# A change to a kernel

A Trainium2 kernel in raw Bass. Each change is traced through the code before it is run; then its result is given, and at the end why.

## The inputs

From the reference program:

~~~python
D_MODEL = 1024
BATCH = 1
SEQ = 256
DEPTH = 2
N_A = DEPTH // 2
N_B = DEPTH - N_A
GLA_HEADS = 4
GLA_QK = D_MODEL // 2
GLA_V = D_MODEL
GLA_HEAD_K = GLA_QK // GLA_HEADS
GLA_HEAD_V = GLA_V // GLA_HEADS
GATE_RANK = 16
GATE_TAU = 16.0
GLA_CHUNK = 64
GLA_IN = 2 * GLA_QK + 2 * GLA_V + GATE_RANK
SB_HEADS = 16
SB_HEAD_DIM = D_MODEL // SB_HEADS
BLOCK_Q = 128
D_FF = 4 * D_MODEL
DEEPNORM_ALPHA = (2.0 * DEPTH) ** 0.25
DEEPNORM_BETA = (8.0 * DEPTH) ** -0.25
LN_EPS = 1e-5
RMS_EPS = 1e-6
HEAD_DIM = 64
N_FOX_HEADS = D_MODEL // (2 * HEAD_DIM)
N_RET_HEADS = D_MODEL // (2 * HEAD_DIM)
FOX_WIDTH = N_FOX_HEADS * HEAD_DIM
RET_WIDTH = N_RET_HEADS * HEAD_DIM
MIX_WIDTH = FOX_WIDTH + RET_WIDTH
D_FF_2 = -(-8 * D_MODEL // (3 * 128)) * 128
CONV_WIDTH = 3
PLE_DIM = 256
Q_BLOCK = 128
RET_CHUNK = 128
ROPE_BASE = 10000.0
NORM_EPS = 1e-6
GN_EPS = 1e-5
IN_SIZES = (FOX_WIDTH, FOX_WIDTH, FOX_WIDTH, N_FOX_HEADS, RET_WIDTH, RET_WIDTH, RET_WIDTH, RET_WIDTH)
def setup_inputs(seed=0):
    out = dict(first_inputs(seed))
    for name, value in second_inputs(seed + 1).items():
        if name != "x":
            out[name + "_2"] = value
    return out
def setup_inputs(seed=0):
    import zlib
    import numpy as np
    out = dict(_drawn_inputs(seed))
    spreads = {}
    factors = {'gla_b_a': 4.48,
     'gla_norm_g': 8.0,
     'forget_bias_2': 25.52,
     'conv_b_2': 8.0,
     'ple_norm_w_2': 5.037}
    for name, (base, spread) in spreads.items():
        noise = np.random.default_rng([zlib.crc32(name.encode()), seed]).standard_normal(out[name].shape)
        drawn = base * np.exp(spread * noise) if base else spread * noise
        out[name] = __import__('jax').numpy.asarray(drawn.astype(out[name].dtype))
    for name, factor in factors.items():
        out[name] = (out[name] * factor).astype(out[name].dtype)
    return out
~~~

## The kernel

This version passes the check below. Parts that the changes do not touch are left out, as marked.

~~~python
import concourse.bass as bass
from concourse import mybir
from contextlib import ExitStack
import numpy as np
S = 256
D = 1024
NT = D // 128
FF = 4096
FF2 = 2816
DEPTH = 2
CW = 2048
N_UP = FF // 256
N_FF = FF2 // 256
FT = FF2 // 128
ALPHA = (2.0 * DEPTH) ** 0.25
LN_EPS, RMS_EPS = 1e-5, 1e-6
GN_EPS = LN_EPS
GLA_H, SB_H, FOX_H, RET_H = 4, 16, 8, 8
GLA_SCALE = 128 ** -0.5
C_GLA_IN = 0
C_GLA_O = C_GLA_IN + 12
C_MLP = [C_GLA_O + 4, 0]
# ... lines 23 to 27 left out
C_IN = [C_B2 + PER_B2 * n for n in range(DEPTH)]
C_OUT = [c + 14 for c in C_IN]
C_FFN = [c + 18 for c in C_IN]
# ... lines 31 to 33 left out
RAW, SPLIT = 6, 3
AHEAD = 2
FREE = dict(gla_in=0, mlp0=12, sb_in=12 + N_UP, mlp1=24 + N_UP, in0=24 + 2 * N_UP, in1=38 + 2 * N_UP)
ZERO = dict(mlp0=0, mlp1=1, ffn0=2, ffn1=3)
H_OF = {1: 0, 2: 4, 3: 8, 5: 12, 7: 16, 11: 18}
# ... lines 39 to 43 left out
def build_program(nc, xT, wstream, wa1, wa2, wf, fbias, pT, params, consts, decay, out):
# ... lines 45 to 47 left out
    with ctx:
        def sb(name, shape, dt=f32):
            return ctx.enter_context(nc.sbuf_tensor(name, shape, dt))
        def sem(name):
            return ctx.enter_context(nc.semaphore(name))
        raw = sb("raw", [128, RAW, CW])
        whi = sb("whi", [128, SPLIT, CW], f32r)
        wlo = sb("wlo", [128, SPLIT, CW], f32r)
        hT = sb("hT", [128, NT, S])
        xhi = sb("xhi", [128, NT, S], f32r)
        xlo = sb("xlo", [128, NT, S], f32r)
        y = sb("y", [128, NT, S])
        sq = sb("sq", [128, NT, S])
        qT = sb("qT", [128, NT, S])
        kT = sb("kT", [128, NT, S])
        v = sb("v", [128, 2, D])
        gT = sb("gT", [128, NT, S])
# ... lines 65 to 79 left out
        def par(name, i):
            return pv[:, PV[name] + i:PV[name] + i + 1]
        ident, blk, tri, neg, perm = (const(n, 128) for n in ("ident", "blk", "tri", "neg", "perm"))
        ones = const("ones", 128)
# ... lines 84 to 87 left out
        yf, sqf, qf, kf, gf = (flat(t) for t in (y, sq, qT, kT, gT))
        rs = misc[:, 2048:3072]
        rs1 = misc[:, 2048:2304]
        dec = misc[:, 0:2048].rearrange("p (h s) -> p h s", h=RET_H)
        def wide(ap, n):
            return ap.unsqueeze(1).to_broadcast([ap.shape[0], n, ap.shape[1]])
        def pair(t, j):
            return t[:, 2 * j:2 * j + 2, :]
        def two(ap):
            return ap.rearrange("p (t s) -> p t s", t=2)
        acc = ctx.enter_context(nc.psum_tensor("acc", [128, NT, S], f32))
        ring = ctx.enter_context(nc.psum_tensor("ring", [128, 4, 512], f32))
        def bank(i):
            return ring[:, i, :]
        def acc_bank(i):
            return acc[:, 2 * i:2 * i + 2, :].rearrange("p t s -> p (t s)")
        def in_bank(j):
            return j if j < 4 else j % 2
        raw_in = [sem(f"raw_in{i}") for i in range(RAW)]
        hi_made, lo_made = sem("hi_made"), sem("lo_made")
        chunk_used = sem("chunk_used")
        gemm_free = sem("gemm_free")
        const_in, x_in, par_in, dec_in, p_in = (sem(n) for n in ("const_in", "x_in", "par_in", "dec_in", "p_in"))
        out_made, out_in = sem("out_made"), sem("out_in")
        acc_zero, acc_done, out_done = sem("acc_zero"), sem("acc_done"), sem("out_done")
        xh_made, x_made, h_made = sem("xh_made"), sem("x_made"), sem("h_made")
        y_made, mean_done, yc_made = sem("y_made"), sem("mean_done"), sem("yc_made")
        sq_made, var_done, rs_made = (sem(n) for n in ("sq_made", "var_done", "rs_made"))
        hid_sq, hid_hi, hid_lo = sem("hid_sq"), sem("hid_hi"), sem("hid_lo")
        a_copied, conv_step, conv_made, gelu_made = (sem(n) for n in ("a_copied", "conv_step", "conv_made", "gelu_made"))
# ... lines 118 to 124 stand in the diff
         g_ud, g_st, g_od, g_sq, g_var, g_rs) = (sem("gla_" + n) for n in (
             "a1_done", "a1_copied", "gate_done", "ln", "cum", "exp", "kend", "dec", "attd", "attc", "attm",
             "ktd", "ktc", "ud", "st", "od", "sq", "var", "rs"))
        s_z, s_ln, s_sp, s_L, s_lw, s_w, s_wm, s_o = (sem("sb_" + n) for n in ("z", "ln", "sp", "L", "lw", "w", "wm", "o"))
        f_log, f_logit, f_ln, f_cum, f_z, f_mx, f_e, f_p, f_td, f_tc, f_o = (
            sem("fox_" + n) for n in ("log", "logit", "lnf", "cum", "z", "mx", "e", "p", "td", "tc", "o"))
        r_rot, r_rdy, r_s, r_m, r_o, r_c, r_mean, r_yc, r_sq, r_var, r_rs = (
            sem("ret_" + n) for n in ("rot", "rdy", "s", "m", "o", "c", "mean", "yc", "sq", "var", "rs"))
        class Own:
            def __init__(self, eng, s):
                self.eng, self.s, self.n = eng, s, 0
            def mark(self, ins):
                self.n += 1
                ins.then_inc(self.s, 1)
# ... lines 139 to 141 left out
            def sync(self, ins):
                self.need(self.mark(ins))
        block = ctx.enter_context(nc.Block())
        @block.sync
        def _(sp):
# ... lines 147 to 149 left out
            with sp.Fori(1, N_CHUNKS // RAW) as m:
                for j in range(RAW):
                    sp.wait_ge(lo_made, m * RAW + (j + 1 - RAW))
                    sp.dma_start(raw[:, j, :], wstream[m * RAW + j]).then_inc(raw_in[j], 16)
            for c in range(N_CHUNKS // RAW * RAW, N_CHUNKS):
                sp.wait_ge(lo_made, c + 1 - RAW)
# ... lines 156 to 160 left out
        def split_hi(act, c, m=0):
            if c >= N_CHUNKS:
                return
            act.wait_ge(raw_in[c % RAW], m * 16 + 16 * (c // RAW + 1))
            if c >= SPLIT:
                act.wait_ge(chunk_used, m * RAW + (c - SPLIT + 1))
            act.copy(whi[:, c % SPLIT, :], raw[:, c % RAW, :]).then_inc(hi_made, 1)
        def split_lo(dve, c, m=0):
            if c >= N_CHUNKS:
                return
            dve.wait_ge(hi_made, m * RAW + (c + 1))
            if c >= SPLIT:
                dve.wait_ge(chunk_used, m * RAW + (c - SPLIT + 1))
            dve.tensor_tensor(wlo[:, c % SPLIT, :], raw[:, c % RAW, :], whi[:, c % SPLIT, :].bitcast(f32),
                              ALU.subtract).then_inc(lo_made, 1)
        @block.tensor
        def _(pe):
            def three(o, l1, l2, r1, r2, start, stop, **kw):
                pe.matmul(o, l1, r1, start=start, stop=False, **kw)
                pe.matmul(o, l1, r2, start=False, stop=False, **kw)
                return pe.matmul(o, l2, r1, start=False, stop=stop, **kw)
            def gemm(c, b, x_need=None, tokens_out=False, m=0):
# ... lines 183 to 185 left out
                if x_need is not None:
                    for k in range(NT):
                        if k % 2 == 0:
                            pe.wait_ge(x_made, 4 * x_need + k // 2 + 1)
                        for t in range(2):
                            w = slice(k * 256 + t * 128, k * 256 + t * 128 + 128)
                            mm = three(outs[t], wh[:, w], wl[:, w], xhi[:, k, :], xlo[:, k, :], k == 0 and t == 0,
                                       k == NT - 1, skip_group_check=True)
                    mm.then_inc(chunk_used, 1)
                    return
                for t in range(2):
                    for k in range(NT):
                        if tokens_out:
                            tok, w = slice(t * 128, t * 128 + 128), slice(k * 256, k * 256 + 256)
                            mm = three(outs[t], xhi[:, k, tok], xlo[:, k, tok], wh[:, w], wl[:, w], k == 0, k == NT - 1)
                        else:
                            w = slice(k * 256 + t * 128, k * 256 + t * 128 + 128)
                            mm = three(outs[t], wh[:, w], wl[:, w], xhi[:, k, :], xlo[:, k, :], k == 0, k == NT - 1)
                mm.then_inc(chunk_used, 1)
            def down(c, s, m=0, last=False):
                pe.wait_ge(lo_made, m * RAW + (c + 1))
                for k in range(2):
                    for t in range(NT):
                        w = slice(k * D + t * 128, k * D + t * 128 + 128)
                        mm = three(acc[:, t, :], whi[:, c % SPLIT, w], wlo[:, c % SPLIT, w], hhi[:, s, k, :],
                                   hlo[:, s, k, :], False, False, skip_group_check=True)
                        if last and k == 1 and t % 2 and t < NT - 1:
                            mm.then_inc(acc_done, 1)
                mm.then_inc(chunk_used, 1)
            def sums(src, made, base, o, done):
                for t in range(NT):
                    if t % 2 == 0:
                        pe.wait_ge(made, base + t // 2 + 1)
                    mm = pe.matmul(o, ones, src[:, t, :], start=(t == 0), stop=(t == NT - 1))
                mm.then_inc(done, 1)
            def layer_norm(n):
# ... lines 222 to 228 stand in the diff
                for j in range(4):
                    pe.wait_ge(y_made, 4 * (6 + 3 * L) + j + 1)
                    for k in range(2):
                        for t in (2 * j, 2 * j + 1):
                            w = slice(k * D + t * 128, k * D + t * 128 + 128)
                            mm = three(acc[:, t, :], whi[:, c % SPLIT, w], wlo[:, c % SPLIT, w], hhi[:, 2, k, :],
                                       hlo[:, 2, k, :], k == 0 and t % 2 == 0, k == 1, skip_group_check=True)
                mm.then_inc(chunk_used, 1)
# ... lines 237 to 242 stand in the diff
                        pe.wait_ge(gemm_free, free + j - 3)
                    gemm(c + j, j % 4, x_need if j == 0 else None, j in tokens)
                    if j in between:
                        between[j]()
                pe.wait_ge(gemm_free, free + n)
            def mlp(n, x_need):
                c0, free, h0 = C_MLP[n], FREE[f"mlp{n}"], N_UP * n
                gemm(c0, 0, x_need)
                pe.wait_ge(acc_zero, ZERO[f"mlp{n}"] + 1)
                with pe.Fori(0, (N_UP - 1) // 3) as m:
                    for i in range(1, 4):
                        cu = c0 + 2 * i - 1
# ... lines 255 to 260 left out
            def ffn(L, x_need):
                c0, b = C_FFN[L], N_FF * L
# ... lines 263 to 280 left out
            def scores(b, l, r):
                pe.matmul(b[:, 0:256], l[:, 0:128], r, start=True, stop=False, skip_group_check=True)
                return pe.matmul(b[:, 256:384], l[:, 128:256], r[:, 128:256], start=False, stop=False,
                                 skip_group_check=True)
            def values(t, h, col, W):
                o = acc[head(h), t, :]
                pe.matmul(o, v[:, 0, col:col + 64], W[:, 0:256], start=True, stop=False, skip_group_check=True)
                return pe.matmul(o[:, 128:256], v[:, 1, col:col + 64], W[:, 256:384], start=False, stop=True,
                                 skip_group_check=True)
            def gate_input():
# ... lines 291 to 293 left out
                for k in range(NT):
                    mm = pe.matmul(acc[0:16, 0, :], wa1_sb[:, k, :], hT[:, k, :], start=(k == 0), stop=(k == NT - 1))
                mm.then_inc(a1_done, 1)
            def gate_logits():
                pe.wait_ge(a1_copied, 1)
                for h in range(GLA_H):
                    mm = pe.matmul(acc[:, 2 + h, :], wa2_sb[:, h * 128:h * 128 + 128], a1_sb,
                                   start=(h % 2 == 0), stop=True, skip_group_check=True)
                mm.then_inc(gate_done, 1)
            wide_product(C_GLA_IN, 12, FREE["gla_in"], 0, range(4, 8), {0: gate_input, 1: gate_logits})
            for h in range(GLA_H):
                pe.wait_ge(g_kend, h + 1)
                for t in range(2):
                    mm = pe.transpose(ring[:, t, h * 128:h * 128 + 128], kT[:, 4 + h, t * 128:t * 128 + 128], ident)
            mm.then_inc(g_ktd, 1)
            pe.wait_ge(g_dec, 1)
            for t in range(2):
                tok = slice(t * 128, t * 128 + 128)
                for h in range(GLA_H):
                    mm = pe.matmul(ring[:, 2 + t, h * 128:h * 128 + 128], kT[:, h, tok], qT[:, h, tok],
                                   start=True, stop=True)
                mm.then_inc(g_attd, 1)
            pe.wait_ge(g_ktc, 1)
            keT = two(yf[:, 0:1024])
            for n in range(3):
                r = slice(64 * (n % 2), 64 * (n % 2) + 64)
                if n:
                    pe.wait_ge(g_st, n)
                for h in range(GLA_H):
                    mm = pe.matmul(ring[:, h // 2, (h % 2) * 256:(h % 2) * 256 + 256],
                                   keT[r, n // 2, h * 128:h * 128 + 128], v[r, n // 2, h * 256:h * 256 + 256],
                                   start=True, stop=True)
                mm.then_inc(g_ud, 1)
# ... lines 327 to 332 stand in the diff
                    for t in range(2):
                        pe.matmul(acc[:, 2 * h + e, t * 128:t * 128 + 128], v[:, t, ec:ec + 128],
                                  attm[:, t, h * 128:h * 128 + 128], start=True, stop=False, skip_group_check=True)
                        for n in (2 * t, 2 * t + 1):
                            if n:
                                sc = (n - 1) * 1024 + ec
                                mm = pe.matmul(acc[:, 2 * h + e, n * 64:n * 64 + 64], misc[:, sc:sc + 128],
# ... lines 340 to 353 stand in the diff
            wide_product(C_SB_IN, 12, FREE["sb_in"], 3, range(4, 8), {})
            for i in range(SB_H + 4):
                if i < SB_H:
                    h = i
                    if h >= 4:
                        pe.wait_ge(s_w, h - 3)
                    scores(bank(h % 4), kT[head(h), h // 2, :], qT[head(h), h // 2, :]).then_inc(s_z, 1)
                if 0 <= i - 2 < SB_H:
                    h = i - 2
                    b, L = bank(h % 4), yf[:, (h % 2) * 384:(h % 2) * 384 + 384]
                    pe.wait_ge(s_L, h + 1)
                    pe.matmul(b[:, 0:256], tri, L[:, 0:256], start=False, stop=False, skip_group_check=True)
                    pe.matmul(b[:, 128:256], neg, L[:, 256:384], start=False, stop=False, skip_group_check=True)
                    pe.matmul(b[:, 256:384], tri, L[:, 256:384], start=False, stop=True,
                              skip_group_check=True).then_inc(s_lw, 1)
                if 0 <= i - 4:
                    h = i - 4
                    pe.wait_ge(s_wm, h + 1)
                    values(h // 2, h, h * 64, sqf[:, (h % 3) * 384:(h % 3) * 384 + 384]).then_inc(s_o, 1)
# ... lines 373 to 376 left out
            for L in range(DEPTH):
                X = 6 + 4 * L
                def norm_and_forget():
# ... lines 380 to 382 left out
                    for k in range(NT):
                        mm = pe.matmul(acc[0:FOX_H, 0, :], wf_sb[:, L, k, :], hT[:, k, :], start=(k == 0),
                                       stop=(k == NT - 1))
                    mm.then_inc(f_log, 1)
                def scale_column():
                    pe.wait_ge(rs_made, 4 + 3 * L + 1)
                    for t in range(2):
                        mm = pe.matmul(acc[:, 4, t:t + 1], rs1[:, t * 128:t * 128 + 128], ident[:, 0:1],
                                       start=(t == 0), stop=True, skip_group_check=True)
                    mm.then_inc(r_col_done, 1)
                def rotate(n):
# ... lines 394 to 398 left out
                    for t in range(4, NT):
                        mm = pe.matmul(acc[:, t, :], perm, (kT if n else qT)[:, t, :], start=(t % 2 == 0),
                                       stop=True, skip_group_check=True)
                    mm.then_inc(r_rot, 1)
                def fox_step(i):
                    done = FOX_H * L
                    if i < FOX_H:
# ... lines 406 to 414 left out
                        pe.matmul(b[:, 0:128], ones[0:FOX_H, :], nc_h[:, 0:128], start=False, stop=False,
                                  skip_group_check=True)
                        pe.matmul(b[:, 128:384], ones[0:FOX_H, :], nc_h, start=False, stop=True,
                                  skip_group_check=True).then_inc(f_z, 1)
# ... lines 419 to 427 left out
                    if 0 <= i - 2:
# ... lines 429 to 432 left out
                        values(h // 2, h, h * 64,
                               sqf[:, 1152 + (h % 2) * 384:1536 + (h % 2) * 384]).then_inc(f_o, 1)
# ... lines 435 to 446 left out
                for i in range(RET_H + 2):
                    if i < RET_H:
# ... lines 449 to 458 left out
                        scores(bank((2 + h) % 4), kT[head(h), t, :], qT[head(h), t, :]).then_inc(r_s, 1)
                    if i >= 2:
                        h = i - 2
                        pe.wait_ge(r_m, RET_H * L + h + 1)
                        values(4 + h // 2, h, 512 + h * 64,
                               sqf[:, (h % 3) * 384:(h % 3) * 384 + 384]).then_inc(r_o, 1)
                for j in range(2):
# ... lines 466 to 489 stand in the diff
                    if j == 3:
                        pe.wait_ge(rs_made, 4 + 3 * L + 3)
# ... lines 492 to 498 stand in the diff
            for dst, src in ((pv[:, :], params), (wa1_sb[:, :, :], wa1), (wa2_sb[:, :], wa2), (wf_sb[:, :, :, :], wf),
                             (fb_sb[:, :], fbias)):
                act.dma_start(dst, src).then_inc(par_in, 16)
            act.dma_start(cst[:, :], consts).then_inc(const_in, 16)
            def x_high(X, src, waits):
                for j in range(4):
                    act.wait_ge(*waits(j))
                    act.copy(pair(xhi, j), src(j)).then_inc(xh_made, 1)
            def from_h(X):
                return lambda j: (h_made, H_OF[X] + j + 1)
            def squares(n, src, made, base):
                for j in range(4):
                    act.wait_ge(made, base + j + 1)
                    act.activation(pair(sq, j), pair(src, j), ACT.Square).then_inc(sq_made, 1)
            def power(r, psum, scale, eps):
                own.sync(act.activation(r, psum, ACT.Ln, bias=eps_col[eps], scale=scale))
                return act.activation(r, r, ACT.Exp, scale=-0.5)
            def inverse_root(n, psum, eps):
                act.wait_ge(var_done, n + 1)
                power(rs1, psum, 1 / D, eps).then_inc(rs_made, 1)
# ... lines 519 to 521 left out
            def weighted_high(n, w, i0, j):
                act.wait_ge(y_made, 4 * (4 + n) + j + 1)
                for t in (2 * j, 2 * j + 1):
                    ins = act.activation(xhi[:, t, :], hT[:, t, :], ACT.Copy, scale=par(w, i0 + t))
                ins.then_inc(xh_made, 1)
            def squares_of_h(n):
                squares(4 + n, hT, y_made, 4 * (4 + n))
            def evacuate(c, n, dest, between):
                for j in range(n):
                    split_hi(act, c + j + AHEAD)
                    act.wait_ge(chunk_used, c + j + 1)
# ... lines 533 to 541 left out
            def ahead(c, n):
                for j in range(n):
                    split_hi(act, c + j + AHEAD)
            def mlp(n):
                c0, free, h0 = C_MLP[n], FREE[f"mlp{n}"], N_UP * n
# ... lines 547 to 561 left out
            def ffn(L):
                c0, b = C_FFN[L], N_FF * L
# ... lines 564 to 592 left out
            def a1_copy():
                act.wait_ge(a1_done, 1)
                act.copy(a1_sb, acc[0:16, 0, :]).then_inc(a1_copied, 1)
            def gate_ln():
# ... lines 597 to 603 left out
                act.activation(sqf[:, 0:1024], sqf[:, 0:1024], ACT.Ln, bias=1.0).then_inc(g_ln, 1)
            def gate_exp():
                act.wait_ge(g_cum, 2)
                act.activation(yf[:, 0:1024], yf[:, 0:1024], ACT.Exp, scale=1 / 16).then_inc(g_exp, 1)
                act.activation(sqf[:, 0:1024], yf[:, 1024:2048], ACT.Exp, scale=1 / 16).then_inc(g_exp, 1)
                act.activation(sqf[:, 1024:2048], yf[:, 1024:2048], ACT.Exp, scale=-1 / 16).then_inc(g_exp, 1)
            def gla_dest(j):
                if j < 4:
                    return pair(qT if j < 2 else kT, j % 2), None, None
                if j < 8:
                    return v_part(j - 4), None, None
                return pair(gT, j - 8), ACT.Silu, 1.0
            evacuate(C_GLA_IN, 12, gla_dest, {0: a1_copy, 1: gate_ln, 4: gate_exp})
            load_exp_ln()
            act.wait_ge(g_ktd, 1)
            own.mark(act.copy(yf[:, 0:512], ring[:, 0, :]))
            act.copy(yf[:, 512:1024], ring[:, 1, :]).then_inc(g_ktc, 1)
# ... lines 621 to 634 stand in the diff
            mlp(0)
            ln_part(1)
            x_high(3, lambda j: pair(hT, j), from_h(3))
            def sb_dest(j):
                if j < 4:
                    return pair(kT, j), None, None
                if j < 8:
# ... lines 642 to 644 left out
            for i in range(SB_H + 2):
                if i < SB_H:
                    h = i
                    a, b = gf[:, (h % 2) * 384:(h % 2) * 384 + 384], bank(h % 4)[:, 0:384]
# ... lines 649 to 667 left out
            for L in range(DEPTH):
                X = 6 + 4 * L
# ... lines 670 to 774 left out
        def _(dve):
            own = Own(dve, dve_own)
            def x_low(X, src, js=range(4)):
                for j in js:
                    dve.wait_ge(xh_made, 4 * X + j + 1)
                    dve.tensor_tensor(pair(xlo, j), src(j), pair(xhi, j).bitcast(f32), ALU.subtract).then_inc(x_made, 1)
            def ahead(c, n):
                for j in range(n):
                    split_lo(dve, c + j + AHEAD)
            def zero_acc(s, n):
                dve.wait_ge(s, n)
                dve.memset(acc[:, :, :], 0.0).then_inc(acc_zero, 1)
            def residual(j, psum):
                dve.scalar_tensor_tensor(pair(y, j), pair(hT, j), ALPHA, psum, ALU.mult, ALU.add).then_inc(y_made, 1)
            def layer_norm(n, X):
                dve.wait_ge(y_made, 4 * n + 4)
                dve.wait_ge(mean_done, n + 1)
                for j in range(4):
                    dve.scalar_tensor_tensor(pair(y, j), wide(bank(0)[:, 0:S], 2), -1 / D, pair(y, j), ALU.mult,
                                             ALU.add).then_inc(yc_made, 1)
                dve.wait_ge(yc_made, 4 * n + 4)
                dve.wait_ge(rs_made, n + 1)
                for j in range(4):
                    own.sync(dve.tensor_tensor(pair(y, j), pair(y, j), wide(rs1, 2), ALU.mult))
                    for t in (2 * j, 2 * j + 1):
                        ins = dve.tensor_scalar(hT[:, t, :], y[:, t, :], par("ln_g", 8 * n + t), par("ln_b", 8 * n + t),
                                                ALU.mult, ALU.add)
                    ins.then_inc(y_made if X is None else h_made, 1)
                    for i in ([j - 1] if j else []) + ([3] if j == 3 else []):
                        if X is None:
                            weighted_low(6, "attn_w", 0, [i])
                        else:
                            x_low(X, lambda i: pair(hT, i), [i])
            def weighted_low(X, w, i0, js=range(4)):
                for j in js:
                    dve.wait_ge(xh_made, 4 * X + j + 1)
                    for t in (2 * j, 2 * j + 1):
# ... lines 812 to 817 stand in the diff
                    for t in (2 * j, 2 * j + 1):
                        ins = dve.scalar_tensor_tensor(y[:, t, :], hT[:, t, :], par("fin_w", t), rs1, ALU.mult, ALU.mult)
                    ins.then_inc(out_made, 1)
            def mlp(n):
                c0, free, h0 = C_MLP[n], FREE[f"mlp{n}"], N_UP * n
                def hidden(i, m=0):
                    s = i % 3
                    dve.wait_ge(gemm_free, m * 3 + (free + i + 1))
                    dve.tensor_tensor(pair(kT, s), pair(qT, s), pair(qT, s), ALU.mult).then_inc(hid_sq, 1)
                    dve.wait_ge(hid_sq, m * 3 + (h0 + i + 1))
                    dve.wait_ge(hid_hi, m * 3 + (h0 + i + 1))
                    dve.tensor_tensor(hlo[:, s, :, :], pair(kT, s), hhi[:, s, :, :].bitcast(f32),
                                      ALU.subtract).then_inc(hid_lo, 1)
                split_lo(dve, c0 + AHEAD)
                hidden(0)
                with dve.Fori(0, (N_UP - 1) // 3) as m:
                    for i in range(1, 4):
                        cu = c0 + 2 * i - 1
                        split_lo(dve, cu + AHEAD, m)
# ... lines 837 to 842 stand in the diff
                else:
                    dve.wait_ge(chunk_used, c + 1)
            def ffn(L):
                c0, b = C_FFN[L], N_FF * L
                pads = qf[:, 0:1032].rearrange("p (a s) -> p a s", a=4)[:, :, 0:2]
                own.sync(dve.memset(pads, 0.0))
                def a_part(c, i, m=0):
                    s = i % 2
                    dve.wait_ge(chunk_used, m * RAW + (c + 1))
                    pad = qf[:, s * 516:s * 516 + 516].rearrange("p (t s) -> p t s", t=2)
                    dve.tensor_tensor(pad[:, :, 2:258], two(bank(2 * s)), wide(rs1, 2), ALU.mult).then_inc(a_copied, 1)
                def conv(i, m=0):
                    s = i % 2
                    dve.wait_ge(a_copied, m * 2 + (b + i + 1))
                    for step in range(3):
                        for t in range(2):
# ... lines 859 to 862 left out
                            if step == 0:
                                bias = pv[:, bass.ds(tile + (PV["conv_b"] + L * FT), 1)]
                                ins = dve.tensor_scalar(o, qf[:, at:at + 256], w, bias, ALU.mult, ALU.add)
                            else:
                                ins = dve.scalar_tensor_tensor(o, qf[:, at:at + 256], w, o, ALU.mult, ALU.add)
                        ins.then_inc(conv_step if step < 2 else conv_made, 1)
                        if step < 2:
                            dve.wait_ge(conv_step, m * 4 + (2 * (b + i) + step + 1))
                def gated(c, i, m=0):
# ... lines 872 to 874 left out
                    dve.tensor_tensor(a, a, wide(rs1, 2), ALU.mult).then_inc(gelu_scaled, 1)
                    dve.wait_ge(gelu_scaled, m * 2 + (b + i + 1))
                    dve.wait_ge(chunk_used, m * RAW + (c + 1))
# ... lines 878 to 910 left out
            for L in range(DEPTH):
                w = pv[:, PV["attn_w"] + 8 * L:PV["attn_w"] + 8 * L + 8].unsqueeze(2).to_broadcast([128, NT, FOX_H])
                ins = dve.tensor_tensor(wf_sb[:, L, :, :], wf_sb[:, L, :, :], w, ALU.mult)
# ... lines 914 to 932 left out
            for h in range(GLA_H):
                dve.tensor_tensor(kT[:, 4 + h, :], kT[:, h, :], y[:, h, :], ALU.mult).then_inc(g_kend, 1)
            split_lo(dve, 6 + AHEAD)
            dve.wait_ge(g_exp, 3)
            dve.wait_ge(g_kend, GLA_H)
            own.mark(dve.scalar_tensor_tensor(qf[:, 0:1024], qf[:, 0:1024], GLA_SCALE, sqf[:, 0:1024], ALU.mult, ALU.mult))
            dve.tensor_tensor(kf[:, 0:1024], kf[:, 0:1024], sqf[:, 1024:2048], ALU.mult).then_inc(g_dec, 1)
            for c in range(7, 12):
                split_lo(dve, c + AHEAD)
            for n in range(3):
                dve.wait_ge(g_ud, n + 1)
                for h in range(GLA_H):
                    u = ring[:, h // 2, (h % 2) * 256:(h % 2) * 256 + 256]
                    at = n * 1024 + h * 256
                    if n == 0:
                        ins = dve.tensor_copy(misc[:, at:at + 256], u)
                    else:
                        d = sqf[:, h * 256 + n * 64 + 63:h * 256 + n * 64 + 64]
                        ins = dve.scalar_tensor_tensor(misc[:, at:at + 256], misc[:, at - 1024:at - 768], d, u,
# ... lines 952 to 967 stand in the diff
                    split_lo(dve, c + j + AHEAD)
                    dve.wait_ge(chunk_used, c + j + 1)
                    residual(j, two(bank(j)))
            def after_mlp(n):
                for j in range(4):
# ... lines 973 to 979 stand in the diff
            layer_norm(1, 3)
            ahead(C_SB_IN, 12)
            for h in range(SB_H):
                s = (h % 2) * 384
                dve.wait_ge(s_ln, h + 1)
                if h >= 2:
                    dve.wait_ge(s_lw, h - 1)
                dve.scalar_tensor_tensor(yf[:, s:s + 384], bank(h % 4)[:, 0:384], 0.0, gf[:, s:s + 384], ALU.max,
                                         ALU.add).then_inc(s_sp, 1)
            x_low(4, lambda j: pair(acc, j))
            zero_acc(x_made, 20)
            after_product(C_SB_O, 2)
            layer_norm(2, 5)
            mlp(1)
            after_mlp(1)
            layer_norm(3, None)
            def add_to_h(j, psum):
                dve.tensor_tensor(pair(hT, j), pair(hT, j), psum, ALU.add).then_inc(y_made, 1)
            for L in range(DEPTH):
                X = 6 + 4 * L
# ... lines 1000 to 1005 stand in the diff
                dve.wait_ge(f_log, L + 1)
                dve.tensor_tensor(cum[:, 1, :], acc[0:FOX_H, 0, :], rs1[0:FOX_H, :], ALU.mult).then_inc(f_logit, 1)
                def scaled(j, dest, scale=1.0):
                    dve.wait_ge(chunk_used, C_IN[L] + j + 1)
                    if j in (6, 12):
                        dve.wait_ge(gemm_free, FREE[f"in{L}"] + j)
                    dve.scalar_tensor_tensor(dest, two(bank(in_bank(j))), scale, wide(rs1, 2), ALU.mult,
                                             ALU.mult).then_inc(gemm_free, 1)
                scaled(0, pair(qT, 0), 0.125)
                dve.wait_ge(f_ln, L + 1)
                own.sync(dve.tensor_scalar(cum[:, 1, :], cum[:, 1, :], fb_sb[:, L:L + 1], 0.0, ALU.add, ALU.min))
                own.sync(dve.tensor_tensor(cum[:, 1, :], cum[:, 1, :], cum[:, 0, :], ALU.subtract))
                own.sync(dve.tensor_tensor_scan(cum[:, 2, :], cst[0:FOX_H, CONST["ones"]:CONST["ones"] + S], cum[:, 1, :],
                                                0.0, ALU.mult, ALU.add))
                dve.scalar_tensor_tensor(y[0:FOX_H, :, :], wide(cum[:, 2, :], FOX_H), -1.0,
                                         ident[0:FOX_H, 0:FOX_H].unsqueeze(2).to_broadcast([FOX_H, FOX_H, S]),
                                         ALU.mult, ALU.mult).then_inc(f_cum, 1)
# ... lines 1023 to 1027 left out
                def rotary(n):
# ... lines 1029 to 1032 left out
                    dve.tensor_tensor(t, t, turned, ALU.add).then_inc(r_rdy, 1)
                for j in range(4, 14):
# ... lines 1035 to 1055 left out
                    if h < FOX_H:
# ... lines 1057 to 1059 left out
                        dve.tensor_scalar(P[:, 128:384], P[:, 128:384], st[:, 7:8], None, ALU.mult).then_inc(f_p, 1)
# ... lines 1061 to 1067 left out
                for h in range(RET_H):
# ... lines 1069 to 1073 left out
                    dve.tensor_tensor(sqf[:, s + 256:s + 384], b[:, 256:384], dec[:, h, 0:128],
                                      ALU.mult).then_inc(r_m, 1)
# ... lines 1076 to 1079 left out
                for j in range(2):
                    dve.wait_ge(r_mean, 2 * L + j + 1)
                    dve.scalar_tensor_tensor(pair(y, 2 + j), pair(acc, 2 + j), -1 / 64, pair(y, 2 + j), ALU.mult,
                                             ALU.add).then_inc(r_yc, 1)
                dve.wait_ge(r_yc, 2 * L + 2)
                for j in range(2):
                    r, t = rs[:, j * 512:j * 512 + 512], yf[:, 1024 + j * 512:1536 + j * 512]
                    dve.wait_ge(r_rs, 2 * L + j + 1)
                    own.sync(dve.tensor_tensor(t, t, r, ALU.mult))
                    dve.wait_ge(silu_made, 2 * L + j + 1)
                    dve.tensor_tensor(t, t, gf[:, j * 512:j * 512 + 512], ALU.mult).then_inc(h_made, 1)
                    x_low(X + 1, lambda i: pair(y, i), [2 + j])
                split_lo(dve, C_OUT[L] + 1 + AHEAD)
# ... lines 1093 to 1111 stand in the diff
                    if j == 0:
                        dve.wait_ge(rs_made, 4 + 3 * L + 3)
                    dve.wait_ge(chunk_used, C_GATE[L] + j + 1)
                    dve.tensor_tensor(pair(kT, j), two(bank(j)), wide(rs1, 2), ALU.mult).then_inc(z_scaled, 1)
                    if j == 3 and L + 1 < DEPTH:
                        weighted_low(X + 4, "attn_w", 8 * L + 8, (0, 1))
                    dve.wait_ge(sig_made, 4 * L + j + 1)
                    own.sync(dve.tensor_tensor(pair(kT, j), pair(kT, j), pair(acc, j), ALU.mult))
                    add_to_h(j, pair(kT, j))
            final_norm()
        @block.gpsimd
        def _(pool):
            own = Own(pool, pool_own)
# ... lines 1125 to 1136 left out
            for i in range(SB_H + 2):
# ... lines 1138 to 1140 left out
                if i >= 2:
                    h = i - 2
                    pool.wait_ge(s_w, h + 1)
                    strict(sqf[:, (h % 3) * 384:(h % 3) * 384 + 384]).then_inc(s_wm, 1)
def _tiles(a, n=None):
    return np.ascontiguousarray(a.reshape(-1, 128, a.shape[-1]).transpose(1, 0, 2))
def _cols(w):
    n = w.shape[1] // 256
    return w.reshape(NT, 128, n, 256).transpose(2, 1, 0, 3).reshape(n, 128, CW)
def _rows(w):
    n = w.shape[0] // 256
# ... lines 1152 to 1158 stand in the diff
        for s in range(1, N_UP):
            parts.extend([up[s:s + 1], down[s - 1:s]])
        parts.append(down[N_UP - 1:])
    mlp(0)
    parts.extend([_cols(i["kv_w"]), _cols(i["sb_w_q"][0]), _cols(i["sb_w_o"][0])])
    mlp(1)
    for n in range(DEPTH):
        w = i["w_in_2"][n]
        fq, fk, fv, rq, rk, rv, rg = (w[:, a:a + 512] for a in (0, 512, 1024, 1544, 2056, 2568, 3080))
        parts.extend(_cols(p) for p in (fq, fk, fv, rq, rk, rv, rg))
        parts.append(_rows(i["w_out_2"][n]))
        up, down = i["w_up_2"][n], _rows(i["w_down_2"][n])
        a, g = _cols(up[:, :FF2]), _cols(up[:, FF2:])
# ... lines 1172 to 1176 left out
    return np.concatenate(parts, axis=0)
# ... lines 1178 to 1183 left out
def _constants():
# ... lines 1185 to 1192 left out
    parts = dict(ident=p == f, ones=np.ones((128, 256)), blk=p // 64 == f // 64, tri=-(p >= f).astype(float),
# ... lines 1194 to 1226 left out
~~~

## The check

Each version is built for the chip and then run in the instruction-level simulator with its race detector on. The run must end, and the outputs must be finite and agree with the reference within bounds. A version can fail by a data race, a semaphore race, a deadlock, NaN or inf, wrong values, a read of memory that it has not written, or a refusal by the build. The simulator fills memory that was never written with NaN and refuses most reads of bytes that still belong to an earlier tile.

## Change 1, to the kernel above

~~~diff
--- before.py
+++ after.py
@@ -118,7 +118,7 @@
         prod_made, prod_hi, prod_lo = sem("prod_made"), sem("prod_hi"), sem("prod_lo")
         p_hi, p_lo, sig_made = sem("p_hi"), sem("p_lo"), sem("sig_made")
         wf_made, r_col_done, r_col_copied = sem("wf_made"), sem("r_col_done"), sem("r_col_copied")
-        silu_made = sem("silu_made")
+        silu_made, sq_summed = sem("silu_made"), sem("sq_summed")
         z_scaled, gelu_scaled = sem("z_scaled"), sem("gelu_scaled")
         dve_own, act_own, pool_own = sem("dve_own"), sem("act_own"), sem("pool_own")
         (a1_done, a1_copied, gate_done, g_ln, g_cum, g_exp, g_kend, g_dec, g_attd, g_attc, g_attm, g_ktd, g_ktc,
@@ -222,7 +222,8 @@
                 sums(y, y_made, 4 * n, bank(0)[:, 0:S], mean_done)
                 sums(sq, sq_made, 4 * n, bank(1)[:, 0:S], var_done)
             def squares_sum(n, o):
-                sums(sq, sq_made, 4 * (4 + n), o, var_done)
+                pe.wait_ge(sq_summed, n + 1)
+                pe.matmul(o, ones, sq[:, 0, :], start=True, stop=True).then_inc(var_done, 1)
             def ple_projection(c, L):
                 pe.wait_ge(lo_made, c + 1)
                 pe.wait_ge(p_lo, L + 1)
@@ -237,6 +238,25 @@
             def product(c, x_need):
                 for j in range(4):
                     gemm(c + j, j, x_need if j == 0 else None)
+            def product_by_rows(c0, X, before_high, after_first):
+                for j in range(4):
+                    c = c0 + j
+                    pe.wait_ge(lo_made, c + 1)
+                    pe.wait_ge(x_made, 4 * X + j + 1)
+                    for half in range(2):
+                        if j == 0 and half and before_high is not None:
+                            pe.wait_ge(*before_high)
+                        for k in range(2):
+                            for t in range(4 * half, 4 * half + 4):
+                                w = slice(k * D + t * 128, k * D + t * 128 + 128)
+                                mm = three(bank(t // 2)[:, (t % 2) * 256:(t % 2) * 256 + 256], whi[:, c % SPLIT, w],
+                                           wlo[:, c % SPLIT, w], xhi[:, 2 * j + k, :], xlo[:, 2 * j + k, :],
+                                           j == 0 and k == 0 and t % 2 == 0, j == 3 and k == 1, skip_group_check=True)
+                                if j == 3 and k == 1 and t % 2 and t < NT - 1:
+                                    mm.then_inc(out_done, 1)
+                    mm.then_inc(chunk_used, 1)
+                    if j == 0 and after_first is not None:
+                        after_first()
             def wide_product(c, n, free, x_need, tokens, between):
                 for j in range(n):
                     if j >= 4:
@@ -327,6 +347,14 @@
             pe.wait_ge(g_attm, 2)
             pe.wait_ge(g_st, 3)
             attm = two(sqf[:, 1024:2048])
+            def variance(h):
+                pe.wait_ge(g_sq, h + 1)
+                if h >= 2:
+                    pe.wait_ge(g_rs, h - 1)
+                for e in range(2):
+                    mm = pe.matmul(bank(2 + h % 2)[:, 0:256], ones, kT[:, 2 * h + e, :],
+                                   start=(e == 0), stop=(e == 1))
+                mm.then_inc(g_var, 1)
             for h in range(GLA_H):
                 for e in range(2):
                     ec = h * 256 + e * 128
@@ -340,14 +368,10 @@
                                                qT[:, h, n * 64:n * 64 + 64], start=False, stop=True,
                                                skip_group_check=True)
                 mm.then_inc(g_od, 1)
-            for h in range(GLA_H):
-                pe.wait_ge(g_sq, h + 1)
-                for e in range(2):
-                    mm = pe.matmul(ring[:, 2 + h // 2, (h % 2) * 256:(h % 2) * 256 + 256], ones, sq[:, 2 * h + e, :],
-                                   start=(e == 0), stop=(e == 1))
-                if h % 2:
-                    mm.then_inc(g_var, 1)
-            product(C_GLA_O, 1)
+                if h:
+                    variance(h - 1)
+            variance(GLA_H - 1)
+            product_by_rows(C_GLA_O, 1, (g_rs, GLA_H), None)
             layer_norm(0)
             mlp(0, 2)
             layer_norm(1)
@@ -466,24 +490,12 @@
                     pe.wait_ge(r_c, 2 * L + j + 1)
                     pe.matmul(acc_bank(2 + j), blk, yf[:, 1024 + j * 512:1536 + j * 512], start=True,
                               stop=True).then_inc(r_mean, 1)
-                for j in range(4):
-                    c = C_OUT[L] + j
-                    pe.wait_ge(lo_made, c + 1)
-                    pe.wait_ge(x_made, 4 * (X + 1) + j + 1)
-                    for k in range(2):
-                        for t in range(NT):
-                            w = slice(k * D + t * 128, k * D + t * 128 + 128)
-                            mm = three(bank(t // 2)[:, (t % 2) * 256:(t % 2) * 256 + 256], whi[:, c % SPLIT, w],
-                                       wlo[:, c % SPLIT, w], xhi[:, 2 * j + k, :], xlo[:, 2 * j + k, :],
-                                       j == 0 and k == 0 and t % 2 == 0, j == 3 and k == 1, skip_group_check=True)
-                            if j == 3 and k == 1 and t % 2 and t < NT - 1:
-                                mm.then_inc(out_done, 1)
-                    mm.then_inc(chunk_used, 1)
-                    if j == 0:
-                        for e in range(2):
-                            pe.wait_ge(r_sq, 2 * L + e + 1)
-                            pe.matmul(acc_bank(2 + e), blk, sqf[:, e * 512:e * 512 + 512], start=True,
-                                      stop=True).then_inc(r_var, 1)
+                def variances():
+                    for e in range(2):
+                        pe.wait_ge(r_sq, 2 * L + e + 1)
+                        pe.matmul(acc_bank(2 + e), blk, sqf[:, e * 512:e * 512 + 512], start=True,
+                                  stop=True).then_inc(r_var, 1)
+                product_by_rows(C_OUT[L], X + 1, None, variances)
                 ffn(L, X + 2)
                 ple_projection(C_PROJ[L], L)
                 for j in range(4):
@@ -492,7 +504,7 @@
                     gemm(C_GATE[L] + j, j, X + 3 if j == 0 else None)
                     if j == 0:
                         squares_sum(3 * L + 2, bank(3)[:, 0:S])
-            squares_sum(6, bank(0)[:, 0:S])
+            sums(sq, sq_made, 4 * (4 + 6), bank(0)[:, 0:S], var_done)
         @block.scalar
         def _(act):
             own = Own(act, act_own)
@@ -621,14 +633,25 @@
             for t in range(2):
                 act.wait_ge(g_attd, t + 1)
                 act.copy(sqf[:, 1024 + t * 512:1536 + t * 512], ring[:, 2 + t, :]).then_inc(g_attc, 1)
-            for h in range(GLA_H):
-                act.wait_ge(g_od, h + 1 if h < 2 else GLA_H)
-                act.activation(pair(sq, h), pair(acc, h), ACT.Square).then_inc(g_sq, 1)
-            for j in range(2):
-                act.wait_ge(g_var, j + 1)
-                power(rs[:, j * 512:j * 512 + 512], bank(2 + j), 1 / 256, RMS_EPS).then_inc(g_rs, 1)
-            x_high(1, lambda j: pair(y, j), from_h(1))
-            ahead(C_GLA_O, 4)
+            split_hi(act, C_GLA_O + AHEAD)
+            def squares_of_o(h):
+                act.wait_ge(g_od, h + 1)
+                act.activation(pair(kT, h), pair(acc, h), ACT.Square).then_inc(g_sq, 1)
+            def inverse_root_of_o(h):
+                act.wait_ge(g_var, h + 1)
+                power(rs[:, h * 256:h * 256 + 256], bank(2 + h % 2)[:, 0:256], 1 / 256, RMS_EPS).then_inc(g_rs, 1)
+            def high_of_o(h):
+                act.wait_ge(h_made, H_OF[1] + h + 1)
+                act.copy(pair(xhi, h), pair(y, h)).then_inc(xh_made, 1)
+            for i in range(GLA_H + 3):
+                if i < GLA_H:
+                    squares_of_o(i)
+                if 0 <= i - 1 < GLA_H:
+                    inverse_root_of_o(i - 1)
+                if 0 <= i - 3:
+                    high_of_o(i - 3)
+            for j in range(1, 4):
+                split_hi(act, C_GLA_O + j + AHEAD)
             ln_part(0)
             x_high(2, lambda j: pair(hT, j), from_h(2))
             act.dma_start(misc[:, 0:2048], decay).then_inc(dec_in, 16)
@@ -812,6 +835,11 @@
                         ins = dve.scalar_tensor_tensor(xlo[:, t, :], hT[:, t, :], par(w, i0 + t),
                                                        xhi[:, t, :].bitcast(f32), ALU.mult, ALU.subtract)
                     ins.then_inc(x_made, 1)
+            def sum_squares(n):
+                dve.wait_ge(sq_made, 4 * (4 + n) + 4)
+                own.sync(dve.tensor_tensor(sq[:, 0:4, :], sq[:, 0:4, :], sq[:, 4:8, :], ALU.add))
+                own.sync(dve.tensor_tensor(sq[:, 0:2, :], sq[:, 0:2, :], sq[:, 2:4, :], ALU.add))
+                dve.tensor_tensor(sq[:, 0, :], sq[:, 0, :], sq[:, 1, :], ALU.add).then_inc(sq_summed, 1)
             def final_norm():
                 dve.wait_ge(rs_made, 4 + 6 + 1)
                 for j in range(4):
@@ -837,6 +865,11 @@
                         hidden(i, m)
                         split_lo(dve, cu + 1 + AHEAD, m)
                 split_lo(dve, c0 + 2 * N_UP - 1 + AHEAD)
+            def rows_ready(inst, c, j):
+                if j < 3:
+                    dve.wait_ge(out_done, 3 * inst + j + 1)
+                else:
+                    dve.wait_ge(chunk_used, c + 4)
             def acc_ready(inst, c, j):
                 if j < 3:
                     dve.wait_ge(acc_done, 3 * inst + j + 1)
@@ -952,16 +985,18 @@
                                                        ALU.mult, ALU.add)
                 ins.then_inc(g_st, 1)
                 dve.wait_ge(g_st, n + 1)
-            for j in range(2):
-                dve.wait_ge(g_rs, j + 1)
-                for h in (2 * j, 2 * j + 1):
-                    own.sync(dve.tensor_tensor(pair(y, h), pair(acc, h), wide(rs[:, h * 256:h * 256 + 256], 2), ALU.mult))
-                    for e in range(2):
-                        t = 2 * h + e
-                        ins = dve.scalar_tensor_tensor(y[:, t, :], y[:, t, :], par("gla_g", e), gT[:, t, :],
-                                                       ALU.mult, ALU.mult)
-                    ins.then_inc(h_made, 1)
-                    x_low(1, lambda i: pair(y, i), [h])
+            split_lo(dve, C_GLA_O + AHEAD)
+            for h in range(GLA_H):
+                dve.wait_ge(g_rs, h + 1)
+                own.sync(dve.tensor_tensor(pair(y, h), pair(acc, h), wide(rs[:, h * 256:h * 256 + 256], 2), ALU.mult))
+                for e in range(2):
+                    t = 2 * h + e
+                    ins = dve.scalar_tensor_tensor(y[:, t, :], y[:, t, :], par("gla_g", e), gT[:, t, :],
+                                                   ALU.mult, ALU.mult)
+                ins.then_inc(h_made, 1)
+                if h:
+                    x_low(1, lambda i: pair(y, i), [h - 1])
+            x_low(1, lambda i: pair(y, i), [GLA_H - 1])
             zero_acc(x_made, 8)
             def after_product(c, n):
                 for j in range(4):
@@ -973,7 +1008,11 @@
                     acc_ready(ZERO[f"mlp{n}"], C_MLP[n] + 2 * N_UP - 1, j)
                     residual(j, pair(acc, j))
             dve.wait_ge(x_made, 8)
-            after_product(C_GLA_O, 0)
+            for j in range(1, 4):
+                split_lo(dve, C_GLA_O + j + AHEAD)
+            for j in range(4):
+                rows_ready(0, C_GLA_O, j)
+                residual(j, two(bank(j)))
             layer_norm(0, 2)
             mlp(0)
             after_mlp(0)
@@ -1000,6 +1039,7 @@
                 if L:
                     weighted_low(X, "attn_w", 8 * L, (2, 3))
                     split_lo(dve, C_IN[L] - 1 + AHEAD)
+                sum_squares(3 * L)
                 split_lo(dve, C_IN[L] + AHEAD)
                 split_lo(dve, C_IN[L] + 1 + AHEAD)
                 dve.wait_ge(rs_made, 4 + 3 * L + 1)
@@ -1093,19 +1133,18 @@
                 zero_acc(x_made, 4 * (X + 1) + 4)
                 split_lo(dve, C_OUT[L] + 2 + AHEAD)
                 for j in range(4):
-                    if j < 3:
-                        dve.wait_ge(out_done, 3 * L + j + 1)
-                    else:
-                        dve.wait_ge(chunk_used, C_OUT[L] + 4)
+                    rows_ready(L + 1, C_OUT[L], j)
                     add_to_h(j, two(bank(j)))
                 weighted_low(X + 2, "ffn_w", 8 * L)
                 split_lo(dve, C_OUT[L] + 3 + AHEAD)
+                sum_squares(3 * L + 1)
                 ffn(L)
                 for j in range(4):
                     acc_ready(ZERO[f"ffn{L}"], C_FFN[L] + 3 * N_FF - 1, j)
                     add_to_h(j, pair(acc, j))
                 weighted_low(X + 3, "ple_w", 8 * L)
                 split_lo(dve, C_PROJ[L] + AHEAD)
+                sum_squares(3 * L + 2)
                 for j in range(4):
                     if j < 3:
                         split_lo(dve, C_GATE[L] + j + AHEAD)
@@ -1152,7 +1191,7 @@
     return w.reshape(n, 2, 128, D).transpose(0, 2, 1, 3).reshape(n, 128, CW)
 def _stream(i):
     w = i["gla_w_in"][0]
-    parts = [_cols(w[:, 0:3072]), _cols(i["gla_w_o"][0])]
+    parts = [_cols(w[:, 0:3072]), _rows(i["gla_w_o"][0])]
     def mlp(n):
         up, down = _cols(i["mlp_w_up"][n]), _rows(i["mlp_w_down"][n])
         parts.append(up[0:1])
~~~

### Trace

1. Hunks in order.
 a. New semaphore `sq_summed`.
 b. `squares_sum` on PE: one matmul of `ones` with `sq[:, 0, :]`, waiting on `sq_summed`.
 c. New `product_by_rows`: ring banks 0..3, `chunk_used`, `out_done`.
 d. `variance(h)` on PE: `bank(2 + h % 2)`, squares now in `kT`, `g_sq`, `g_rs`, `g_var`. The GLA output product goes by rows.
 e. The retention output product calls the same helper, with `variances` after its first chunk.
 f. The final norm uses `sums` with base 40.
 g. ACT: per-head squares, roots and high halves, interleaved; splits of chunks 14..17 moved.
 h. DVE: `sum_squares`, `rows_ready`, per-head GLA output, moved splits, out_done instances 0, 1, 2.
 i. Stream: `gla_w_o` laid out by `_rows`.

2. Layout. `_rows` gives chunk j, partition p, column k*D + col = weight row 256j + 128k + p. The matmul takes `w` at k*D + t*128 with `xhi[:, 2 * j + k, :]`. `y[:, 2h+e]` holds value rows 256h + 128e. Both agree, and four chunks are still four chunks, so the later `C_*` constants do not shift.

3. Does `rs` collide with a live state? `rs = misc[:, 2048:3072]`, and for n = 3 PE reads `misc[:, sc:sc + 128]` with sc = 2048 + h*256 + e*128, the same bytes. The old code wrote `rs` only after all heads. Now root(0) writes 2048:2304 while PE may be reading for head 2. Root h writes only 2048 + 256h up to +256, exactly the state of head h. It waits on `g_var` h+1, which follows `g_sq` h+1, which follows `g_od` h+1. Heads h+1 and up read other columns, so the bytes are disjoint.

4. Why `kT` for the squares? `attm` is `sqf[:, 1024:2048]`, that is `sq[:, 4:8]`, still read by later heads; writing there would race. Are the readers of `kT` finished? Transposes read kT[4:8], and ACT waited `g_ktd` 1. Scores read kT[0:4], and ACT waited `g_attd` 2. The DVE writers precede `g_dec` and `g_kend`, both upstream of those. Each variance waits `g_sq` h+1 before reading its pair. Covered.

5. PSUM in this part. var(0) writes bank 2, which held scores; ACT copied it before issuing squares, and PE also waited `g_attm` 2. var(1) takes bank 3. var(2) waits `g_rs` 1, so root(0) has read bank 2. var(3) waits `g_rs` 2, so bank 3 is free. ACT squares acc bank h only after `g_od` h+1, while PE is on acc bank h+1. DVE reads acc bank h after `g_rs` h+1, by which time ACT's read of that bank is done. No pair of engines shares a bank unordered.

6. Cycle check, PE against ACT. PE: od0, od1, var0, od2, var1, od3, var2, var3. ACT: sq0; sq1, root0; sq2, root1; sq3, root2, high0; root3, high1; high2; high3. sq1 needs od1, issued before var0. root0 needs var0, which needs sq0. sq2 needs od2, after var0. sq3 needs od3, after var1. var2 needs sq2 and root0. high0 needs `h_made` 1, which DVE gives after `g_rs` 1. DVE at h = 1 waits xh_made 5 = high0, needing root2 first, which needs no DVE output. At h = 3 it waits xh_made 7 = high2; root3 is already behind it. No cycle.

7. Split counts. ACT's evacuate ends at chunk 13, then `split_hi(act, C_GLA_O + AHEAD)` is 14: raw slot 2 at 48, chunk_used >= 12, reached when gla_in ends. DVE splits 14 after `g_st` 3, waiting hi_made 15. PE product: j=0 needs lo_made 13 and x_made 5; j=1, 14 and 6; j=2, 15 and 7; j=3, 16 and 8. Chunk 15 is split once chunk_used is 13 (j=0 done), 16 at 14, 17 at 15 (j=2, needing only lo_made 15). SP's chunk 17 needs lo_made 12. All progress, and mlp(0) starts at chunk 16 with 16 and 17 split, as `AHEAD` requires.

8. Product banks. For j=0 half 0, PE writes banks 0 and 1, which held the last `u` values; PE waited `g_st` 3. Half 1 starts banks 2 and 3 after `g_rs` 4, so ACT's last read is over. Start is given at j=0, k=0, even t: it clears the whole bank, and the odd tile then finds clear bits and overwrites, as the Trainium skill's PSUM page describes. Later matmuls accumulate. No second start comes in the same bank.

9. Handover. At j=3, k=1, `out_done` follows t=1 (half 0), t=3 (half 0), t=5 (half 1). At t=1 both k have run for t=0 and 1, so bank 0 is complete; likewise banks 1 and 2. Bank 3 goes by chunk_used c+4 = 16. TensorE matmuls complete in program order. `rows_ready` thresholds: instance 0 gives 1..3, L=0 gives 4..6, L=1 gives 7..9. Three calls give nine increments, so they match. `residual(0)` overwrites y pair 0 after x_made 8, hence after both of its readers.

10. `zero_acc(x_made, 8)`: DVE's acc reads were closed by `own.sync`, and ACT's by `g_rs`. PE's product is in the ring. The decay DMA into misc[0:2048] comes after ACT waited `g_od` 4. `xhi` is rewritten only after evacuate's chunk_used 12, and DVE reaches `xlo` after xh_made.

11. `sum_squares(n)`: it waits sq_made 4*(4+n)+4, halves 8 to 4 to 2 with `own.sync`, which covers the same-engine read after write, and the last add carries `sq_summed`. n runs 0..5, one increment each, and PE waits n+1. The n=6 norm has no sum_squares and uses `sums` with base 40. The in-place adds use the same start and shape, in tensor_tensor form, which has no two-port mode. The next writer of `sq` is held behind var_done, which now also follows DVE's adds.

12. Can DVE's new wait close a cycle? At the start of L, DVE has split through C_IN+1, so gemm C_IN can run. ACT's squares wait only y_made, already given. Before ffn, chunk C_OUT+5 = C_FFN+1 is split. Before the gate, C_GATE+1 is split, and the projection's y_made waits lie upstream. ACT's exact order around its squares, and where PE calls squares_sum in in/ffn, are left out. PE was previously blocked at the same point on the same squares, so only an ACT wait on later DVE work could hurt; none is printed.

13. Weighing. Space does not grow apart from one semaphore. Operands are legal: ACT reads PSUM and writes SBUF, and the PE operands are in SBUF. The riskiest new access is root h writing `rs` over the n=2 state while PE is still on later heads; `act.wait_ge(g_var, h + 1)` together with the per-head columns closes it. What remains is the unseen ACT order around `sum_squares`. The forecast is a pass.

Verdict before the run: it passes the check (chance of passing: 88 in 100).

### Result

The version passed the check.

## Why change 1 passed

A near version failed with a data race:

~~~text
PsumBankConflict: PSUM bank conflict (core 0): PE WRITE(ring) and the earlier Activation READ(ring) both use PSUM bank 6, partitions 0-31, and nothing orders them: the earlier instruction is Activation instruction #54 and engine PE is only synchronized with Activation instructions through #53.
Prior Instruction I-6759 : ACT Activation wait:S[gla_var]>=1 out=[dt.float32@misc_set+2048:[[3072, 128], [1, 256]]] in=[dt.float32@ring_set+1024:[[2048, 128], [1, 256]], dt.float32@cst_set+2049:[[2050, 128], [1, 1]], 0.00390625, 0] func=ActivationFunctionType.Ln  update:S[act_own]++1
[cut]
~~~

From that version to this one:

~~~diff
--- before.py
+++ after.py
@@ -350,6 +350,8 @@
             def variance(h):
                 pe.wait_ge(g_sq, h + 1)
+                if h >= 2:
+                    pe.wait_ge(g_rs, h - 1)
                 for e in range(2):
-                    mm = pe.matmul(ring[:, 2 + h // 2, (h % 2) * 256:(h % 2) * 256 + 256], ones, kT[:, 2 * h + e, :],
+                    mm = pe.matmul(bank(2 + h % 2)[:, 0:256], ones, kT[:, 2 * h + e, :],
                                    start=(e == 0), stop=(e == 1))
                 mm.then_inc(g_var, 1)
@@ -638,6 +640,5 @@
             def inverse_root_of_o(h):
                 act.wait_ge(g_var, h + 1)
-                power(rs[:, h * 256:h * 256 + 256], ring[:, 2 + h // 2, (h % 2) * 256:(h % 2) * 256 + 256], 1 / 256,
-                      RMS_EPS).then_inc(g_rs, 1)
+                power(rs[:, h * 256:h * 256 + 256], bank(2 + h % 2)[:, 0:256], 1 / 256, RMS_EPS).then_inc(g_rs, 1)
             def high_of_o(h):
                 act.wait_ge(h_made, H_OF[1] + h + 1)
~~~

The easiest place to break is the ring bank shared by PE's per-head sums and ACT's per-head roots. `variance(h)` now writes `bank(2 + h % 2)[:, 0:256]`, so heads 0 and 1 use different banks. Reuse waits on ACT: `if h >= 2: pe.wait_ge(g_rs, h - 1)` makes head 2 wait for root 0 and head 3 for root 1.

The near version packed heads 0 and 1 into ring bank 2 as two halves, with no `g_rs` wait. Its message names ACT's `Ln` at `ring_set+1024`, which is 2 × 512, ring bank 2. That is PSUM bank 6, as `acc` fills four banks first. It waits `gla_var>=1`, so it is root 0. The PE instruction is cut from the message; it is likely head 1's sum, in the other columns of the bank.

The rule comes from the message and from the Trainium skill's PSUM page: two engines on one bank and quadrant collide even at disjoint columns. The kernel before the change packed two heads per bank too. There, `if h % 2: mm.then_inc(g_var, 1)` released ACT only after both sums were written. A chip run of either version is not run.

The trace in hindsight. The forecast was right. Step 5 decides it: var(1) goes to bank 3, var(2) waits `g_rs` 1, var(3) waits `g_rs` 2. Step 6 shows that these waits close no cycle. Step 13 ranks the `rs` overwrite as the riskiest access, while the near version broke at the bank that step 5 had closed.

Step 12 rests on left-out lines for ACT's order around the squares and for `C_GATE`. Step 11's "held behind var_done" rests on left-out writers of `sq`. The pass settles these doubts for the simulator's run.

To carry over. When a loop over heads is pipelined so that PE writes the next head's sum while ACT reads the last one, check that the two sums lie in different PSUM banks, not just different columns, and that each bank's reuse waits for its reader.
